# A change to a kernel

A Trainium2 kernel in Tile. Each change is traced through the code before it is run; then its result is given, and at the end why.

## The inputs

From the reference program:

~~~python
D_MODEL = 1024
BATCH = 1
SEQ = 256
DEPTH = 1
CHUNK = 64
GLA_HEADS = 4
GLA_DK = 64
GLA_DV = 128
GLA_GATE_RANK = 16
GLA_TAU = 16.0
ATT_HEADS = 8
ATT_DH = 64
IDX_HEADS = 8
IDX_DH = 32
TOPK_MAX = 256
Q_BLOCK = CHUNK
REL_BUCKETS = 32
REL_MAX_DIST = 128
N_GROUPS = 4
EXPERTS_PER_GROUP = 8
N_EXPERTS = N_GROUPS * EXPERTS_PER_GROUP
EXPERT_TOPK = 2
D_EXPERT = 128
EPS = 1e-6
GLA_QK_W = GLA_HEADS * GLA_DK
GLA_V_W = GLA_HEADS * GLA_DV
ATT_W = ATT_HEADS * ATT_DH
IDX_Q_W = IDX_HEADS * IDX_DH
SPLITS = (GLA_QK_W, GLA_QK_W, GLA_V_W, GLA_V_W, GLA_GATE_RANK, ATT_W, ATT_W, ATT_W, IDX_Q_W, IDX_DH, IDX_HEADS, D_MODEL, D_MODEL)
D_IN = 2 * GLA_QK_W + 2 * GLA_V_W + GLA_GATE_RANK + 3 * ATT_W + IDX_Q_W + IDX_DH + IDX_HEADS + 2 * D_MODEL
HEAD_DIM = 64
N_HEADS_FOX = 8
N_HEADS_DIL = 8
D_FOX = N_HEADS_FOX * HEAD_DIM
D_DIL = N_HEADS_DIL * HEAD_DIM
D_MIX = D_FOX + D_DIL
D_PROJ = 3 * D_FOX + 3 * D_DIL + N_HEADS_FOX
BLOCK = 128
ROPE_THETA = 10000.0
NEG = -1e30
def setup_inputs(seed=0):
    out = dict(first_inputs(seed))
    for name, value in second_inputs(seed + 1).items():
        if name != "x":
            out[name + "_2"] = value
    return out
def setup_inputs(seed=0):
    import zlib
    import numpy as np
    out = dict(_drawn_inputs(seed))
    spreads = {}
    factors = {'g_gla': 3.052,
     'g_q': 8.0,
     'g_k': 4.145,
     'b_re': 8.0,
     'q_norm_fox_2': 4.034,
     'q_norm_dil_2': 3.678,
     'k_norm_dil_2': 3.412,
     'out_norm_fox_2': 10.774,
     'out_norm_dil_2': 11.099,
     'b_router_group_2': 15.439,
     'b_router_expert_2': 27.009,
     'norm_ffn_2': 5.396}
    for name, (base, spread) in spreads.items():
        noise = np.random.default_rng([zlib.crc32(name.encode()), seed]).standard_normal(out[name].shape)
        drawn = base * np.exp(spread * noise) if base else spread * noise
        out[name] = jnp.asarray(drawn.astype(out[name].dtype))
    for name, factor in factors.items():
        out[name] = (out[name] * factor).astype(out[name].dtype)
    return out
~~~

## The kernel

This version passes the check below. Parts that the changes do not touch are left out, as marked.

~~~python
import math
from collections import deque
from contextlib import ExitStack
import ml_dtypes
import numpy as np
import concourse.bass as bass
import concourse.tile as tile
from concourse import mybir
from concourse._compat import with_exitstack
F32 = mybir.dt.float32
F32R = mybir.dt.float32r
BF16 = mybir.dt.bfloat16
# ... lines 13 to 17 left out
P = 128
T = 256
NT = 2
D = 1024
EPS = 1e-6
NEG = -1e30
CAP = 32
# ... lines 25 to 28 left out
WCOLS = 4096
# ... lines 30 to 36 left out
        self.at, self.parts, self.n = {}, [], 0
# ... lines 38 to 42 left out
        self.at[name] = (self.n, a.shape[1])
# ... lines 44 to 49 left out
def t5_bucket(rel):
    half, exact = 16, 8
# ... lines 52 to 61 left out
    def feat(name, shape=(8, P)):
# ... lines 63 to 82 left out
    same = (i[:, None] // 64) == (i[None, :] // 64)
# ... lines 84 to 122 left out
def two_blocks(ctx: ExitStack, tc: tile.TileContext, A: dict, at: dict, out: bass.AP):
    nc = tc.nc
    const = ctx.enter_context(tc.tile_pool(name="const", bufs=1))
    more = ExitStack()
    stream_a = ctx.enter_context(tc.tile_pool(name="stream_a", bufs=1))
    psum = ctx.enter_context(tc.tile_pool(name="psum", bufs=1, space=PSUM))
    slots = deque([(stream_a, N_STREAM)] * N_STREAM)
# ... lines 130 to 132 left out
        for _ in range(n):
            slots.insert(where, (pool, n))
    def keep_stream(where):
        pool = ctx.enter_context(tc.tile_pool(name="stream_k", bufs=1))
# ... lines 137 to 152 left out
    def open_phase(name, level="outer"):
        close_phase(level)
        pools[level] = stacks[level].enter_context(tc.tile_pool(name=name, bufs=1, side="right"))
    def bank(name="ps", bufs=4):
        return psum.tile([P, 512], F32, name=name, tag=name, bufs=bufs)
    def acc():
        return bank("acc", 4)
    def wtile(shape, dt=F32, *, tag, bufs, level=None):
        pool = const if level == "const" else pools[level or "outer"]
        return pool.tile(shape, dt, name=tag, tag=tag, bufs=bufs)
    def t4(shape, dt=F32):
        return wtile(shape, dt, tag="b4", bufs=b4[0], level="mid")
    def t5(shape, dt=F32):
        return wtile(shape, dt, tag="b5", bufs=2, level="misc")
    X = const.tile([P, NT, D], F32, name="X")
    packs = {}
    def load_pack(name, level="const"):
        packs[name] = wtile([P, A[name].shape[1]], tag=name, bufs=1, level=level)
        nc.sync.dma_start(packs[name], A[name])
# ... lines 172 to 174 left out
    for tt in range(NT):
        nc.sync.dma_start(X[:, tt, :], A["x"][0, tt * P:(tt + 1) * P, :])
# ... lines 177 to 179 left out
    open_phase("mix1_b4", "mid")
    open_phase("mix1_aT", "inner")
    open_phase("mix1_misc", "misc")
    b4[0] = 8
    def act_tables(name):
        tc.keep_in_program_order(nc.scalar.preload_act_table_set(name))
    LN_EXP = "natural_log_exp_and_others"
    nc.scalar.preload_act_table_set(LN_EXP)
# ... lines 188 to 197 stand in the diff
            tc.keep_in_program_order(
                nc.tensor.matmul(ps, ones_b, ones_b[:, None, :].to_broadcast([P, 4, P]), start=True, stop=True))
    def stream_tile(dt=F32):
        pool, n = slots.popleft()
        slots.append((pool, n))
        return pool.tile([P, WCOLS], dt, name="w", tag="w", bufs=n)
    def wload(src, off, nk, n, step=8):
        pitch = src.shape[-1]
        w = stream_tile()
        for k in range(0, nk, step):
            m = min(step, nk - k)
            nc.sync.dma_start(w[:, k * n:(k + m) * n],
                              bass.AP(tensor=src.tensor, offset=src.offset + off + k * n, ap=[[pitch, P], [1, m * n]]))
        return w[:, :nk * n].rearrange("p (k n) -> p k n", n=n)
    turn = [0, None, 0]
    def split(v):
        n = 1
        for c in v.shape[1:]:
            n *= c
        r = []
        for tag in ("whi", "wlo"):
            t = wtile([P, 512], F32R, tag=tag, bufs=4)[:, :n]
            r.append(t if len(v.shape) == 2 else t.rearrange("p (k n) -> p k n", n=v.shape[2]))
# ... lines 221 to 223 left out
        with tc.high_priority(offset=SPLIT_AHEAD):
# ... lines 225 to 235 left out
    def tok(tt):
        return slice(tt * P, (tt + 1) * P)
    def gemm_tok(ws, hT, accs, then=None):
        for k in range(8):
# ... lines 240 to 242 left out
            for w, ac in zip(ws, accs):
                wh, wl = split(w[:, k, :])
                products([(ac[tt][:, :w.shape[2]], [h[:, k, tok(tt)] for h in hT], (wh, wl), False, k == 0, k == 7, {})
                          for tt in range(NT)])
    def gemm_feat(w, hT, accs):
        for k in range(8):
            wh, wl = split(w[:, k, :])
            sl = [slice(b * P, (b + 1) * P) for b in range(4)]
            products([(accs[b // 2][:, (b % 2) * T:(b % 2 + 1) * T], (wh[:, sl[b]], wl[:, sl[b]]),
                       [h[:, k, :] for h in hT], True, k == 0 and b % 2 == 0, k == 7, {"skip_group_check": True})
                      for b in range(4)])
    def project(src, c0, ns, hT, then=None, step=8):
        ws = [wload(src, 8 * (c0 + sum(ns[:i])), 8, n, step) for i, n in enumerate(ns)]
        ac = [[acc() for _ in range(NT)] for _ in ns]
        gemm_tok(ws, hT, ac, then)
# ... lines 258 to 264 stand in the diff
        nc.vector.tensor_mul(t, y, y)
        nc.vector.tensor_mul(t, t, v)
        nc.vector.tensor_scalar(t, t, -0.5, 1.5, op0=OP.mult, op1=OP.add)
        nc.vector.tensor_mul(y, y, t)
        return y
    def token_rstd(r):
        ss = wtile([P, 2, NT], tag="ss", bufs=2)
        for c in range(2):
            for tt in range(NT):
                junk = wtile([P, 512], tag="sq", bufs=2, level="const")
                nc.scalar.activation(junk, X[:, tt, c * 512:(c + 1) * 512], AF.Square, accum_out=ss[:, c, tt:tt + 1])
        nc.vector.tensor_add(ss[:, 0], ss[:, 0], ss[:, 1])
        r.append(rsqrt_mean(ss[:, 0], NT, 1.0 / D))
    def to_feat(g):
        hi = wtile([P, 8, T], F32R, tag="aT_hi", bufs=1, level="inner")
        lo = wtile([P, 8, T], F32R, tag="aT_lo", bufs=1, level="inner")
        for kp in range(0, 8, 2):
            ps = bank()
            for tt in range(NT):
                for kk in range(2):
                    nc.tensor.transpose(ps[:, kk * T + tt * P:kk * T + (tt + 1) * P],
                                        X[:, tt, (kp + kk) * P:(kp + kk + 1) * P], ident)
            for kk in range(2):
                k = kp + kk
                s = ps[:, kk * T:(kk + 1) * T]
                nc.scalar.activation(hi[:, k, :], s, AF.Copy, scale=g[:, k:k + 1])
# ... lines 291 to 294 left out
        nc.scalar.activation(dst, src, AF.Copy, scale=s)
    def head_norm(ps2, rstd):
        q = t4([P, NT, 512])
        ss = wtile([P, NT, 8], tag="hss", bufs=2)
        for tt in range(NT):
            sq = wtile([P, 512], tag="sq", bufs=2, level="const")
# ... lines 301 to 303 left out
        for tt in range(NT):
# ... lines 305 to 325 left out
        ps = bank()
# ... lines 327 to 375 left out
    def values(scored, v):
        tt, done, sm = scored
# ... lines 378 to 381 left out
        for b in range(0, len(todo), 4):
            ps = bank()
            for q, ((h, prob, r, s), kt) in enumerate(todo[b:b + 4]):
                nc.tensor.transpose(ps[:, q * P:(q + 1) * P], prob[:, r, s, tok(kt)], ident)
            pT = wtile([P, 512], tag="pT", bufs=2, level="const")
            if b % 8:
                nc.scalar.activation(pT, ps, AF.Copy)
            else:
                nc.vector.tensor_copy(pT, ps)
            for q, ((h, prob, r, s), kt) in enumerate(todo[b:b + 4]):
                nc.tensor.matmul(o[:, h * 64:(h + 1) * 64], pT[:, q * P:(q + 1) * P],
                                 v[:, kt, h * 64:(h + 1) * 64], start=kt == 0, stop=kt == tt)
        on = wtile([P, 512], tag="on", bufs=2, level="const")
        nc.vector.tensor_mul(on.rearrange("p (h d) -> p h d", h=8), o.rearrange("p (h d) -> p h d", h=8),
                             rc[:, :, None].to_broadcast([P, 8, 64]))
        return on
# ... lines 398 to 401 left out
    class Route:
        def __init__(self, g, wr, fast):
            self.fast = fast
            self.w = wtile([P, 8, 36], tag="wrg", bufs=1)
            nc.sync.dma_start(self.w.rearrange("p k n -> p (k n)"), A[wr])
            self.g = con(g)
            self.ss = wtile([P, 2, NT], tag="rss", bufs=1, level="const")
# ... lines 409 to 416 stand in the diff
                tc.keep_in_program_order(
                    nc.gpsimd.tensor_mul(self.w, self.w, self.g[:, :, None].to_broadcast([P, 8, 36])))
            xs = X[:, tt, c * 512:(c + 1) * 512]
            ps = bank()
            for k in range(4):
                nc.tensor.transpose(ps[:, k * P:(k + 1) * P], xs[:, k * P:(k + 1) * P], ident)
            h = wtile([P, 512], tag="pT", bufs=2, level="const")
            nc.vector.tensor_copy(h, ps)
            junk = wtile([P, 512], tag="sq", bufs=2, level="const")
            nc.scalar.activation(junk, xs, AF.Square, accum_out=self.ss[:, c, tt:tt + 1])
            for k in range(4):
# ... lines 428 to 437 stand in the diff
    r_ = []
    w = wload(w_in, 8 * IDX, 8, IDX_W, 2)
    load_pack("m1", "misc")
    ek = t4([P, A["ek"].shape[1]])
    packs["ek"] = ek
    nc.sync.dma_start(ek, A["ek"])
    load_pack("ck")
    before_b = const.tile([P, P], BF16, name="before_b")
    causal_b = const.tile([P, P], BF16, name="causal_b")
    relT = wtile([P, 512], tag="sq", bufs=2, level="const")
    dram = ctx.enter_context(tc.tile_pool(name="scratch", bufs=1, space=bass.MemoryType.DRAM))
    rel_d = dram.tile([8, 512], F32, name="rel_d")
    relB = wtile([P, 8, T], tag="relB", bufs=1, level="misc")
    a2 = [acc(), acc()]
# ... lines 452 to 454 left out
    ki = wtile([P, NT, 4, 32], tag="ki", bufs=1, level="misc")
    wi = wtile([P, NT, 8], tag="wi", bufs=1, level="misc")
    for tt in range(NT):
# ... lines 458 to 462 left out
    for tt in range(NT):
        ps = bank()
# ... lines 465 to 469 left out
    for tt in range(NT):
        Kn = P * (tt + 1)
        sc = wtile([P, T], tag="score", bufs=2, level="misc")
# ... lines 473 to 488 left out
        for _ in range(8):
# ... lines 490 to 492 left out
        mk = wtile([P, T], BF16, tag="selmask", bufs=2, level="misc")
# ... lines 494 to 496 left out
    ps = bank()
# ... lines 498 to 509 left out
        ps = bank()
# ... lines 511 to 513 left out
    nc.gpsimd.tensor_copy(before_b, con("before"))
# ... lines 515 to 522 left out
    for tt in range(NT):
        scaled(vb[:, tt, :], a2[tt], rstd[:, tt:tt + 1])
    attT = [t4([P, 4, T], F32R) for _ in range(2)]
    for tt in range(NT):
        on = values(scores(tt, qTd, kTd, add_sel, add_rel, neg_max), vb)
# ... lines 528 to 532 left out
    for tt in range(NT):
# ... lines 534 to 537 left out
    ps = bank()
    for tt in range(NT):
# ... lines 540 to 543 left out
    for tt in range(NT):
        nc.tensor.matmul(zp[:, tt * T:(tt + 1) * T], alrT[:17, tok(tt)], con("wa2")[:17, :], start=True, stop=True)
    la = wtile([P, NT, 256], tag="la", bufs=1, level="misc")
    e = wtile([P, 512], tag="sq", bufs=2, level="const")
# ... lines 548 to 555 left out
    for tt in range(NT):
        nc.tensor.matmul(dp[:, tt * T:(tt + 1) * T], con("after"), la[:, tt, :], start=True, stop=True)
    ed = wtile([P, 512], tag="sq", bufs=2, level="const")
# ... lines 559 to 562 left out
    for tt in range(NT):
# ... lines 564 to 568 left out
        for tt in range(NT):
# ... lines 570 to 574 left out
    ps = bank()
    for pair in range(2):
        for tt in range(NT):
# ... lines 578 to 582 left out
    for tt in range(NT):
        scaled(vg[:, tt, :], a2[tt], rstd[:, tt:tt + 1])
    U = [bank() for _ in range(2)]
    for tt in range(NT):
# ... lines 587 to 604 left out
    for tt in range(NT):
# ... lines 606 to 613 left out
    for r in range(2):
        sq = wtile([P, 512], tag="sq", bufs=2, level="const")
# ... lines 616 to 622 left out
    for tt in range(NT):
        og = wtile([P, 512], tag="on", bufs=2, level="const")
# ... lines 625 to 635 left out
    for tt in range(NT):
        nc.gpsimd.tensor_mul(diag[:, tok(tt)], ident, rstd[:, tt:tt + 1].to_broadcast([P, P]))
    ps = bank()
# ... lines 639 to 661 left out
    route = Route("g_ffn", "wr1", True)
    wo.append(wload(A["w_out"], WCOLS, 8, 512))
    def xh(tt, c):
        return X[:, tt, c * 512:(c + 1) * 512]
    def mixed(b):
        ps = bank()
# ... lines 668 to 672 left out
        mm = wtile([P, 2, T], tag="on", bufs=2, level="const")
# ... lines 674 to 679 left out
    def out_step(c, b, xo):
        wh, wl = split(wo[c][:, b, :])
        products([(xo[tt], (mh[:, b, tok(tt)], ml[:, b, tok(tt)]), (wh, wl), False, b == 0, b == 7, {})
                  for tt in range(NT)])
    xo = [[acc() for _ in range(NT)] for _ in range(2)]
    for b in range(8):
        mixed(b)
    close_phase("mid")
    route.room()
# ... lines 689 to 691 left out
    for b in range(8):
        out_step(1, b, xo[1])
        if b == 1:
            for tt in range(NT):
                nc.vector.tensor_add(xh(tt, 0), xh(tt, 0), xo[0][tt])
        if b == 3:
            route.part(0, 0)
        if b == 5:
            route.part(1, 0)
    for tt in range(NT):
        nc.vector.tensor_add(xh(tt, 1), xh(tt, 1), xo[1][tt])
        route.part(tt, 1)
    def moe(route, gI, br, wgate, wup, wdown, wlast, F, final, total):
        lp, ss, gI = route.lp, route.ss, con(gI)
        nc.vector.tensor_add(ss[:, 0], ss[:, 0], ss[:, 1])
        rstd = rsqrt_mean(ss[:, 0], NT, 1.0 / D)
# ... lines 708 to 716 stand in the diff
        R = range(NT)
        L, v4, eq, em, mk = (small(n, NT, c) for n, c in (("L", 36), ("v4", 4), ("eq", 4), ("em", 32), ("mk", 32)))
        gm, m4 = (small(n, NT, 1) for n in ("gm", "m4"))
        m8, mr = (small(n, NT, 8) for n in ("m8", "mr"))
        nc.gpsimd.memset(mr, 3e38)
        for tt in R:
            nc.vector.scalar_tensor_tensor(L[:, tt], lp[:, tt * 36:(tt + 1) * 36], rstd[:, tt:tt + 1], con(br),
                                           op0=OP.mult, op1=OP.add)
        nc.vector.reduce_max(gm, L[:, :, :4], axis=AX.X)
        nc.vector.tensor_tensor(eq, L[:, :, :4], gm.to_broadcast([P, NT, 4]), op=OP.is_equal)
        nc.vector.tensor_mul(eq, eq, con("rev4")[:, None, :].to_broadcast([P, NT, 4]))
        nc.vector.reduce_max(m4, eq, axis=AX.X)
        nc.vector.tensor_tensor(v4, eq, m4.to_broadcast([P, NT, 4]), op=OP.is_lt)
        nc.vector.scalar_tensor_tensor(em.rearrange("p t (g e) -> p t g e", g=4),
                                       v4[:, :, :, None].to_broadcast([P, NT, 4, 8]), NEG,
                                       L[:, :, 4:].rearrange("p t (g e) -> p t g e", g=4), op0=OP.mult, op1=OP.add)
        for tt in R:
            nc.vector.max(out=m8[:, tt], in_=em[:, tt])
        nc.vector.tensor_copy(mr[:, :, :2], m8[:, :, :2])
        for tt in R:
            nc.vector.match_replace(out=mk[:, tt], in_to_replace=mr[:, tt], in_values=em[:, tt], imm_value=-3e38)
        nc.vector.tensor_scalar(Ab, mk, -2e38, None, op0=OP.is_lt)
        pp = bank()
# ... lines 740 to 744 left out
        nc.tensor.matmul(pp[:, 64:96], ones_b, Ab[:, 1, :], start=False, stop=True)
        nc.vector.scalar_tensor_tensor(pos, Ab, -4096.0, pp[:, :64].rearrange("p (t e) -> p t e", t=2),
                                       op0=OP.mult, op1=OP.add)
# ... lines 748 to 754 stand in the diff
            return S
        keep_warm(4)
        S0 = select(0)
        n1 = F * 8 // 1024
        n2 = F // 128
        per = 2 * n1 + n2
        pieces = LAST_COLUMNS if n2 == 1 else tuple((r, 1) for r in range(n2))
        def wload_columns(c):
            w, r = stream_tile(), []
            for h, n in pieces:
                v = w[:, h * 1024:(h + n) * 1024]
                nc.sync.dma_start(v, bass.AP(tensor=wlast.tensor, offset=wlast.offset + c * P * WCOLS + h * 1024,
                                             ap=[[WCOLS, P], [1, n * 1024]]))
                r.append(v.rearrange("p (e n) -> p e n", e=4))
            return r
        def chunk(what, g, c):
            if what == 2 and g == 7:
                return wload_columns(c)
            src = (wgate, wup, wdown)[what]
            w = stream_tile()
# ... lines 775 to 780 stand in the diff
            if g < 8:
                order.append((0, g, 0))
            if g:
                order += [(2, g - 1, c) for c in range(n2)]
# ... lines 785 to 787 left out
        def fetch(n):
            while len(ready) < min(n, len(order)):
                if not final and len(ready) == len(order) - N_STREAM - 1:
                    shut_stream()
                ready.append(chunk(*order[len(ready)]))
        def take(*what):
            i = order.index(what)
# ... lines 795 to 801 stand in the diff
            nc.scalar.activation(j4[:, tt], L[:, tt, :4], AF.Exp, bias=ng[:, tt], accum_out=gs[:, tt])
            nc.scalar.activation(j8[:, tt, :2], m8[:, tt, :2], AF.Exp, bias=nm[:, tt], accum_out=den[:, tt])
            nc.scalar.activation(ex[:, tt], em[:, tt], AF.Exp, bias=nm[:, tt])
# ... lines 805 to 807 left out
        for tt in R:
            nc.vector.scalar_tensor_tensor(cw[:, tt, :, 1:], Ab[:, tt].rearrange("p (g e) -> p g e", e=4), f[:, tt],
                                           ex[:, tt].rearrange("p (g e) -> p g e", e=4), op0=OP.mult, op1=OP.mult)
            nc.vector.tensor_copy(cw[:, tt, :, 0], rstd[:, tt:tt + 1].to_broadcast([P, 8]))
        most = small("most_f", 1)
        nc.vector.reduce_max(most, pp[:, 64:96], axis=AX.X)
        most_i = wtile([P, 1], I32, tag="most", bufs=1)
        nc.vector.tensor_copy(most_i, most)
        def overflow():
# ... lines 817 to 850 stand in the diff
                        if n2 > 1:
                            v = v[:, :, :, bass.ds(s, 1)]
# ... lines 853 to 896 stand in the diff
                for i, (h, tt) in enumerate(todo):
                    nc.tensor.matmul(ps[:, kk * n:(kk + 1) * n], h[:, tt, kp + kk, :],
                                     S[:, tt].rearrange("p e s -> p (e s)"), start=i == 0, stop=i == len(todo) - 1)
            k = kp % (8 // gn)
            nc.vector.tensor_mul(XT[kp * gn // 8][:, k:k + 2, :], ps[:, :2 * n].rearrange("p (k s) -> p k s", k=2),
# ... lines 902 to 916 stand in the diff
            nc.vector.tensor_mul(sc[:, 1:2], sc[:, 1:2], sc[:, 0:1])
            return ST, sc
        def combine(g, ST, yp, col, n):
            yh, yl = (wtile([P, 512], F32R, tag=tag, bufs=2, level="const")[:, :n] for tag in ("sq", "on"))
# ... lines 921 to 931 stand in the diff
            hid = wtile([P, n2, P], tag="on", bufs=2, level="const")
            nc.vector.scalar_tensor_tensor(hid.rearrange("s c p -> s p c"),
                                           gu[1][:, :F].rearrange("s (p c) -> s p c", c=n2), sc[:, 1:2],
# ... lines 935 to 941 stand in the diff
            nc.scalar.activation(t[:, :n2].rearrange("p c s -> p (c s)"), ps[:, :F], AF.Copy)
            return t
        def down(g, hT_, ST):
# ... lines 945 to 951 stand in the diff
                    for hf in range(2):
                        for j in range(4):
# ... lines 954 to 975 stand in the diff
                overflow()
# ... lines 977 to 989 stand in the diff
                        k = c * kn + kk
                        if i == 0 and fresh and k % 2 == 0 and k < 6:
                            gather(XT, S, k + 2)
                        for j in range(4):
                            mm = nc.tensor.matmul(gu[i][32 * j:32 * j + 32, :F],
                                             XT[k * gn // 8][:, k % (8 // gn), (g % gn) * P + 32 * j:(g % gn) * P + 32 * j + 32],
                                             w[:, j, kk * F:(kk + 1) * F], start=k == 0, stop=k == 7)
                        if i == 0 and c == 0 and kk == kn // 2 - 1 and last:
                            hT_ = turned(last[0])
                    if i == 0 and c == 0 and last:
                        down(g - 1, hT_, last[1])
# ... lines 1001 to 1006 stand in the diff
        down(7, turned(last[0]), last[1])
        if not final:
            more.close()
    moe(route, "g_ffn_i", "br1", A["w_gate"], A["w_up"], A["w_down"], A["w_last"], 128, False, 9)
    open_phase("mix2")
    open_phase("mix2_b4", "mid")
    open_phase("mix2_in", "inner")
# ... lines 1014 to 1019 stand in the diff
    r_ = []
    def add_dil(dst, ps, prs, r, tt, Kn):
        nc.vector.tensor_add(dst, ps, con("ln")[:, None, T - Kn:].to_broadcast([P, len(prs), Kn]))
    def rope_tables(g):
        C = wtile([P, NT, 64], tag="ropeC", bufs=2, level="inner")
        S = wtile([P, NT, 64], tag="ropeS", bufs=2, level="inner")
        cos, sin = (con(n).rearrange("p (t d) -> p t d", t=2) for n in ("cos", "sin"))
        for hf in range(2):
# ... lines 1028 to 1030 left out
            nc.gpsimd.tensor_mul(S[:, :, hf * 32:hf * 32 + 32], sin, go)
        nc.gpsimd.tensor_scalar_mul(S[:, :, :32], S[:, :, :32], -1.0)
        return C, S
    def rope(q, g):
        C, S = rope_tables(g)
        r = t4([P, NT, 512])
        for tt in range(NT):
# ... lines 1038 to 1040 left out
            for hf in range(2):
                nc.vector.tensor_mul(u[:, :, hf * 32:hf * 32 + 32], qv[:, :, 32 - hf * 32:64 - hf * 32],
                                     S[:, tt, None, hf * 32:hf * 32 + 32].to_broadcast([P, 8, 32]))
# ... lines 1044 to 1059 left out
    for tt in range(NT):
# ... lines 1061 to 1067 left out
        junk = wtile([P, 512], tag="sq", bufs=2, level="const")
        feat_split(on, dst, tt, g)
        nc.scalar.activation(junk, on, AF.Square, accum_out=ss[:, tt:tt + 1])
    for tt in range(NT):
        on = values(scores(tt, qTr, kTr, None, add_dil, neg_max), vd)
# ... lines 1073 to 1100 left out
    def add_fox(o, hs, tt, Kn):
        for s, h in enumerate(hs):
            nc.tensor.matmul(o[:, s, :], sel_b[:96, h, :], cb[:96, :Kn], start=s == 0, stop=False,
                             skip_group_check=True)
# ... lines 1105 to 1117 left out
    for tt in range(NT):
        scaled(va[:, tt, :], a2[tt], rstd[:, tt:tt + 1])
    wo2 = [wload(A["w_out_2"], (1 - i) * WCOLS, 4, D) for i in range(2)]
    close_phase("inner")
    route = Route("n_ffn", "wr2", False)
    open_stream(2, 3)
    foxT = [wtile([P, 4, T], F32R, tag="foxT", bufs=2) for _ in range(2)]
    fss = wtile([P, NT], tag="dss", bufs=2)
    def out_part(w, src, tts):
        xo = {(tt, c): acc() for tt in tts for c in range(2)}
        for c in range(2):
            for k in range(4):
                wh, wl = split(w[:, k, c * 512:(c + 1) * 512])
                products([(xo[tt, c], [x[:, k, tok(tt)] for x in src], (wh, wl), False, k == 0, k == 3, {})
                          for tt in tts])
        return xo
    def add_out(xo, rs):
        for (tt, c), a in xo.items():
            nc.vector.scalar_tensor_tensor(xh(tt, c), a, rs[:, tt:tt + 1], xh(tt, c), op0=OP.mult, op1=OP.add)
    on = values(scored[1], va)
    out_branch(on, foxT, fss, 1, con("gof"))
    add_out(out_part(wo2[0], dilT, (0, 1)), rsd)
# ... lines 1140 to 1146 stand in the diff
        xo = out_part(wo2[1], foxT, (tt,))
# ... lines 1148 to 1154 stand in the diff
    at = {n: (k, *v) for k, p in packs.items() for n, v in p.at.items()}
    arrays = {"x": a["x"], **{k: p.array() for k, p in packs.items()}}
    i = np.arange(P)
    sel = ((i[:, None] % 32) == np.arange(8)[None, :]) & (i[:, None] < 96)
    arrays["selrow"] = np.repeat(sel, P, 1).astype(ml_dtypes.bfloat16)
    arrays["wr1"] = router(a["w_rg"], a["w_re"].reshape(D, 32))
    arrays["wr2"] = router(a["w_router_group_2"], a["w_router_expert_2"].reshape(4, D, 8).transpose(1, 0, 2).reshape(D, 32))
    for n, k in (("w_in", 8), ("w_br_gla", 4), ("w_br_att", 4), ("w_out", 8), ("w_in_2", 8)):
        arrays[n] = by_column(a[n][0], k, LOADS[n])
# ... lines 1164 to 1171 stand in the diff
    w = a["w_down_2"][0, 28:].reshape(4, P, 4, 4, 256)
    arrays["w_last_2"] = np.ascontiguousarray(w.transpose(3, 1, 2, 0, 4)).reshape(4, P, WCOLS)
    return arrays, at
def kernel(**inputs):
# ... lines 1176 to 1179 left out
    arrays, at = prepare(inputs)
    nc = _bacc.Bacc("TRN2", target_bir_lowering=False, num_devices=1)
    A = {n: nc.dram_tensor(n, v.shape, _mybir.dt.from_np(v.dtype), kind="ExternalInput").ap()
         for n, v in arrays.items()}
    out = nc.dram_tensor("out", (1, T, D), F32, kind="ExternalOutput").ap()
    with _tile.TileContext(nc) as tc:
        two_blocks(tc, A, at, out)
    r = _run(nc, [arrays], core_ids=[0])
    return r.results[0]["out"]
~~~

## The check

Each version is built for the chip and then run in the instruction-level simulator with its race detector on. The run must end, and the outputs must be finite and agree with the reference within bounds. A version can fail by a data race, a semaphore race, a deadlock, NaN or inf, wrong values, a read of memory that it has not written, or a refusal by the build. The simulator fills memory that was never written with NaN and refuses most reads of bytes that still belong to an earlier tile. Tile gives a tile its slot at its first write; tiles of one tag take their slots in the order in which the code first writes them, while other ready work may be reordered; a deadlock over slots is found when the kernel is built. The race detector takes semaphore waits and drains, with what follows from them, as order. Queue order serves between TensorE's matmuls and transposes, except in the row-tile case below; on another engine it does not order a compute instruction's write after an earlier compute instruction's read, whatever the distance. It also counts as data races, when nothing orders them, two engines on one PSUM bank and 32-partition quadrant, reads included; two matmuls from different row tiles of one tiling mode into one bank and quadrant; and two Pool instructions in which different Q7 cores both read or both write the same 16 partitions, the cores being counted from each operand's start partition. A wait on an engine's compute instruction covers its earlier compute instructions. Most reads of SBUF or PSUM bytes last written under another tensor's name are refused, padding included.

## Change 1, to the kernel above

~~~diff
--- before.py
+++ after.py
@@ -188,10 +188,13 @@
     ident = con("ident")
     ones_b = const.tile([P, P], BF16, name="ones_b")
     nc.gpsimd.memset(ones_b, 1.0)
-    ident_b = const.tile([P, P], BF16, name="ident_b")
-    nc.gpsimd.tensor_copy(ident_b, ident)
-    ones = const.tile([P, P], F32, name="ones")
-    nc.gpsimd.memset(ones, 1.0)
+    def mixer_constants():
+        i = wtile([P, P], BF16, tag="ident_b", bufs=1, level="mid")
+        nc.gpsimd.tensor_copy(i, ident)
+        o = wtile([P, P], F32, tag="ones", bufs=1, level="mid")
+        nc.gpsimd.memset(o, 1.0)
+        return i, o
+    ident_b, ones = mixer_constants()
     def keep_warm(n):
         ps = acc()
         for _ in range(n):
@@ -258,7 +261,7 @@
         return ac if len(ns) > 1 else ac[0]
     def rsqrt_mean(ss, n, scale):
         v, y, t = (wtile([P, 16], tag=tag, bufs=b, level="const")[:, :n]
-                   for tag, b in (("rs_v", 4), ("rs_y", 10), ("rs_t", 4)))
+                   for tag, b in (("rs_v", 2), ("rs_y", 10), ("rs_t", 2)))
         nc.vector.tensor_scalar(v, ss, scale, EPS, op0=OP.mult, op1=OP.add)
         nc.scalar.activation(y, v, AF.Ln)
         nc.scalar.activation(y, y, AF.Exp, scale=-0.5)
@@ -409,8 +412,7 @@
             self.lp, self.first = None, True
         def room(self):
             pool = more.enter_context(tc.tile_pool(name="routed", bufs=1))
-            names = ("H_hi", "H_lo") if self.fast else ("H",)
-            self.H = [pool.tile([P, NT, 8, P], F32R if self.fast else F32, name=n, tag=n, bufs=1) for n in names]
+            self.H = [pool.tile([P, NT, 8, P], F32R, name=n, tag=n, bufs=1) for n in ("H_hi", "H_lo")]
         def part(self, tt, c):
             if self.lp is None:
                 self.lp = bank()
@@ -428,10 +430,10 @@
                 nc.tensor.matmul(self.lp[:, tt * 36:(tt + 1) * 36], h[:, k * P:(k + 1) * P], self.w[:, 4 * c + k, :],
                                  start=self.first, stop=c == 1 and k == 3, skip_group_check=True)
                 self.first = False
-            xv = xs.rearrange("p (q k) -> p k q", k=8)
-            hs = [t[:, tt, :, c * 64:(c + 1) * 64] for t in self.H]
-            nc.scalar.activation(hs[0], xv, AF.Copy)
             if self.fast:
+                xv = xs.rearrange("p (q k) -> p k q", k=8)
+                hs = [t[:, tt, :, c * 64:(c + 1) * 64] for t in self.H]
+                nc.scalar.activation(hs[0], xv, AF.Copy)
                 nc.gpsimd.tensor_sub(hs[1], xv, hs[0].bitcast(F32))
     w_in = A["w_in"]
     hT = to_feat(con("g_mix"))
@@ -708,9 +710,10 @@
         open_phase("moe")
         if len(slots) < total:
             open_stream(total - len(slots), len(slots))
-        H = route.H
-        def small(name, *shape):
-            return wtile([P, *shape], tag=name, bufs=1)
+        H = route.H if route.fast else [X.rearrange("p t (k c) -> p t k c", k=8)]
+        one = 2 if route.fast else 1
+        def small(name, *shape, of=None):
+            return wtile([P, *shape], tag=of or name, bufs=1)
         cw = wtile([P, NT, 8, 5], tag="cw", bufs=1)
         pos = wtile([P, NT, 32], tag="pos", bufs=1)
         Ab = wtile([P, NT, 32], BF16, tag="Ab", bufs=1)
@@ -748,7 +751,7 @@
         gn = 2 if route.fast else 1
         def select(q):
             n = 4 * gn
-            S = wtile([P, NT, n, CAP], F32R if route.fast else F32, tag="S", bufs=2)
+            S = wtile([P, NT, n, CAP], F32R if route.fast else F32, tag="S", bufs=one)
             for tt in R:
                 nc.vector.tensor_tensor(S[:, tt], pos[:, tt, n * q:n * q + n, None].to_broadcast([P, n, CAP]),
                                         con("iota")[:, None, :].to_broadcast([P, n, CAP]), op=OP.is_equal)
@@ -775,6 +778,8 @@
             nc.sync.dma_start(w, bass.AP(tensor=src.tensor,
                                          offset=src.offset + (g * src.shape[1] + c) * P * WCOLS,
                                          ap=[[WCOLS, P], [1, WCOLS]]))
+            if what == 2 and n2 > 1:
+                return [w[:, c_ * 1024:(c_ + 1) * 1024].rearrange("p (e n) -> p e n", e=4) for c_ in range(n2)]
             return w.rearrange("p (e n) -> p e n", e=4)
         order = []
         for g in range(9):
@@ -795,7 +800,7 @@
             fetch(i + 1)
             return ready[i]
         ng, nm, gs, den, f = (small(n, NT, 1) for n in ("ng", "nm", "gs", "den", "f"))
-        j4, j8, ex = (small(n, NT, c) for n, c in (("j4", 4), ("j8", 8), ("ex", 32)))
+        j4, j8, ex = (small(n, NT, c, of=o) for n, c, o in (("j4", 4, "v4"), ("j8", 8, "mr"), ("ex", 32, "mk")))
         nc.vector.tensor_scalar_mul(ng, gm, -1.0)
         nc.vector.tensor_scalar_mul(nm, m8[:, :, 0:1], -1.0)
         for tt in R:
@@ -817,34 +822,35 @@
             count = nc.values_load(most_i[0:1, 0:1], min_val=0, max_val=T,
                                    skip_runtime_bounds_check_because="at most one slot for each token")
             with tc.If(count > CAP):
-                over = wtile([P, NT, 32], tag="over", bufs=1)
+                over = small("over", NT, 32, of="em")
                 nc.vector.tensor_scalar(over, pos, float(CAP - 4096) - 0.5, None, op0=OP.is_gt)
                 for tt in R:
                     ov = over[:, tt].rearrange("p (g e) -> p g e", e=4)
                     nc.vector.tensor_mul(ov, ov, cw[:, tt, :, 1:])
                     nc.vector.tensor_scalar_mul(over[:, tt], over[:, tt], rstd[:, tt:tt + 1])
-                XD = [wtile([P, 4, T], tag="XT", bufs=2) for _ in range(2)]
-                for kp in range(0, 8, 2):
-                    ps = bank()
-                    h = H[0][:, :, kp:kp + 2, :]
-                    if len(H) > 1:
-                        h = wtile([P, 512], tag="sq", bufs=2, level="const").rearrange("p (t k c) -> p t k c", t=2, k=2)
-                        nc.vector.tensor_add(h, H[0][:, :, kp:kp + 2, :].bitcast(F32), H[1][:, :, kp:kp + 2, :].bitcast(F32))
-                    for kk in range(2):
-                        for tt in R:
-                            nc.tensor.transpose(ps[:, kk * T + tt * P:kk * T + (tt + 1) * P], h[:, tt, kk], ident)
-                    for kk in range(2):
-                        k = kp + kk
-                        nc.vector.tensor_scalar_mul(XD[k // 4][:, k % 4, :], ps[:, kk * T:(kk + 1) * T], gI[:, k:k + 1])
                 W = [wtile([P, 512], tag=tag, bufs=2, level="const") for tag in ("sq", "sq", "pT", "pT")]
                 hs = wtile([P, 512], tag="on", bufs=2, level="const")[:, :P]
-                hT_ = wtile([P, T], tag="ST", bufs=3)
+                hT_ = wtile([P, T], tag="ST", bufs=1 + one)
                 ce = wtile([P, NT], tag="ce", bufs=1)
                 kn = 1024 // F
                 m = min(kn, 4)
                 def part(w, flat, off, ap):
                     nc.gpsimd.dma_start(w, bass.AP(tensor=flat.tensor, offset=flat.offset + off, ap=ap))
-                def hidden_part(g, j, s):
+                def turned_in(tts, XD):
+                    for kp in range(0, 8, 2):
+                        ps = misc()
+                        h = H[0][:, :, kp:kp + 2, :]
+                        if len(H) > 1:
+                            h = wtile([P, 512], tag="sq", bufs=2, level="const").rearrange("p (t k c) -> p t k c", t=2, k=2)
+                            nc.vector.tensor_add(h, H[0][:, :, kp:kp + 2, :].bitcast(F32),
+                                                 H[1][:, :, kp:kp + 2, :].bitcast(F32))
+                        n = len(tts) * P
+                        for kk in range(2):
+                            for i, tt in enumerate(tts):
+                                nc.tensor.transpose(ps[:, kk * n + i * P:kk * n + (i + 1) * P], h[:, tt, kk], ident)
+                        for kk in range(2):
+                            nc.vector.tensor_scalar_mul(XD(kp + kk), ps[:, kk * n:(kk + 1) * n], gI[:, kp + kk:kp + kk + 1])
+                def hidden_part(g, j, s, tts, XD):
                     for i, src in enumerate((wgate, wup)):
                         v = src[bass.ds(g, 1)].rearrange("g c p (e k s f) -> (g c p) e k s f", e=4, k=kn, f=P)
                         v = v[:, bass.ds(j, 1)]
@@ -853,44 +859,56 @@
                         for k in range(0, 8, m):
                             part(W[2 * i + k // 4][:, k % 4 * P:(k % 4 + m) * P].rearrange("p (k f) -> p k f", k=m),
                                  v, (k // kn) * P * WCOLS + k % kn * F, [[WCOLS, P], [F, m], [1, P]])
-                    for tt in R:
-                        pg = bank()
+                    for i, tt in enumerate(tts):
+                        pg = misc()
                         for q in range(2):
                             for k in range(8):
-                                nc.tensor.matmul(pg[:, q * P:(q + 1) * P], XD[k // 4][:, k % 4, tok(tt)],
+                                nc.tensor.matmul(pg[:, q * P:(q + 1) * P], XD(k)[:, i * P:(i + 1) * P],
                                                  W[2 * q + k // 4][:, k % 4 * P:(k % 4 + 1) * P],
                                                  start=k == 0, stop=k == 7)
                         nc.scalar.activation(hs, pg[:, :P], AF.Silu, scale=rstd[:, tt:tt + 1])
                         nc.vector.scalar_tensor_tensor(hs, hs, ce[:, tt:tt + 1], pg[:, P:2 * P],
                                                        op0=OP.mult, op1=OP.mult)
-                        pt = bank()
+                        pt = held[2] if final else bank()
                         nc.tensor.transpose(pt[:, :P], hs, ident)
                         nc.vector.tensor_copy(hT_[:, tok(tt)], pt[:, :P])
-                    v = wdown[bass.ds(g, 1)].rearrange("g c (s p) (e n) -> g c s p e n", s=n2, e=4)
-                    v = v[:, :, :, :, bass.ds(j, 1)]
                     if n2 > 1:
-                        v = v[:, :, bass.ds(s, 1)]
-                    for c in range(2):
-                        for r in range(n2):
-                            n = P // n2
-                            part(W[c][r * n:(r + 1) * n], v, r * (n // n2) * WCOLS + c * 512,
-                                 [[WCOLS, n // n2], [P * WCOLS, n2], [1, 512]] if n2 > 1
-                                 else [[WCOLS, P], [1, 512]])
-                    for tt in R:
+                        v = wdown[bass.ds(g, 1)].rearrange("g q (s p) (c e n) -> g q s p c e n", s=n2, c=n2, e=4)
+                        v = v[:, :, bass.ds(s, 1), :, :, bass.ds(j, 1)]
+                        for q in range(4):
+                            part(W[q // 2][:, q % 2 * 256:q % 2 * 256 + 256], v, q * P * WCOLS,
+                                 [[WCOLS, P // n2], [1024, n2], [1, 256]])
+                    else:
+                        v = wdown[bass.ds(g, 1)].rearrange("g c p (e n) -> (g c p) e n", e=4)[:, bass.ds(j, 1)]
                         for c in range(2):
-                            py = bank()
-                            nc.tensor.matmul(py, hT_[:, tok(tt)], W[c], start=True, stop=True)
-                            nc.vector.tensor_add(xh(tt, c), xh(tt, c), py)
-                with tc.For_i(0, 8, 1) as g:
-                    with tc.For_i(0, 4, 1) as j:
-                        nc.vector.tensor_copy(ce, over[:, :, bass.ds(g * 4 + j, 1)].rearrange("p t o -> p (t o)"))
-                        if n2 > 1:
-                            with tc.For_i(0, n2, 1) as s:
-                                hidden_part(g, j, s)
-                        else:
-                            hidden_part(g, j, 0)
+                            part(W[c], v, c * 512, [[WCOLS, P], [1, 512]])
+                    for tt in tts:
+                        for c in range(2):
+                            if final:
+                                nc.tensor.matmul(total_[tt][c], hT_[:, tok(tt)], W[c], start=False, stop=True,
+                                                 skip_group_check=True)
+                            else:
+                                py = bank()
+                                nc.tensor.matmul(py, hT_[:, tok(tt)], W[c], start=True, stop=True)
+                                nc.vector.tensor_add(xh(tt, c), xh(tt, c), py)
+                for tts in ((0, 1),) if route.fast else ((0,), (1,)):
+                    if route.fast:
+                        xd = [wtile([P, 4, T], tag="XT", bufs=2) for _ in range(2)]
+                        XD = lambda k: xd[k // 4][:, k % 4]
+                    else:
+                        xd = wtile([P, 8, P], tag="XT", bufs=1)
+                        XD = lambda k: xd[:, k]
+                    turned_in(tts, XD)
+                    with tc.For_i(0, 8, 1) as g:
+                        with tc.For_i(0, 4, 1) as j:
+                            nc.vector.tensor_copy(ce, over[:, :, bass.ds(g * 4 + j, 1)].rearrange("p t o -> p (t o)"))
+                            if n2 > 1:
+                                with tc.For_i(0, n2, 1) as s:
+                                    hidden_part(g, j, s, tts, XD)
+                            else:
+                                hidden_part(g, j, 0, tts, XD)
         def gather(XT, S, kp):
-            ps = bank()
+            ps = misc(gn == 1)
             n = gn * P
             for kk in range(2):
                 todo = [(h, tt) for tt in R for h in H]
@@ -902,15 +920,15 @@
                                  gI[:, kp:kp + 2, None].to_broadcast([P, 2, n]))
         def scatter(g, S):
             es = slice(4 * (g % gn), 4 * (g % gn) + 4)
-            ps = bank()
+            ps = misc()
             for tt in R:
                 nc.tensor.transpose(ps[:, tok(tt)], S[:, tt, es].rearrange("p e s -> p (e s)").bitcast(F32), ident)
             for tt in R:
                 nc.tensor.matmul(ps[:, T:T + 5], S[:, tt, es].rearrange("p e s -> p (e s)").bitcast(F32),
                                  cw[:, tt, g], start=tt == 0, stop=tt == NT - 1)
-            ST = wtile([P, T], F32R, tag="ST", bufs=3)
+            ST = wtile([P, T], F32R, tag="ST", bufs=1 + one)
             nc.scalar.activation(ST, ps[:, :T], AF.Copy)
-            sc = wtile([P, 8], tag="sc", bufs=3)
+            sc = wtile([P, 8], tag="sc", bufs=1 + one)
             nc.vector.tensor_copy(sc[:, 0:1], ps[:, T:T + 1])
             nc.vector.tensor_mul(sc[:, 4:8], ps[:, T + 1:T + 5], con("owner"))
             nc.vector.reduce_sum(sc[:, 1:2], sc[:, 4:8], axis=AX.X)
@@ -921,11 +939,16 @@
             nc.scalar.activation(yh, yp[:, :n], AF.Copy)
             nc.vector.tensor_sub(yl, yp[:, :n], yh.bitcast(F32))
             for tt in R:
-                ps = bank()
+                if final:
+                    ps = total_[tt][col // 512][:, col % 512:col % 512 + n]
+                else:
+                    ps = bank()[:, :n]
                 for i, y in enumerate((yh, yl)):
-                    nc.tensor.matmul(ps[:, :n], ST[:, tok(tt)], y, start=i == 0, stop=i == 1)
+                    nc.tensor.matmul(ps, ST[:, tok(tt)], y, start=i == 0 and (not final or (g == 0 and col % 512 == 0)),
+                                     stop=i == 1, skip_group_check=final)
                 xs = X[:, tt, col:col + n]
-                nc.vector.tensor_add(xs, xs, ps[:, :n])
+                if not final or g == 7:
+                    nc.vector.tensor_add(xs, xs, ps)
                 if final and g == 7:
                     (nc.scalar if col >= 768 else nc.gpsimd).dma_start(out[0, tok(tt), col:col + n], xs)
         def hidden(gu, sg, sc):
@@ -935,7 +958,7 @@
                                            sg[:, :F].rearrange("s (p c) -> s p c", c=n2), op0=OP.mult, op1=OP.mult)
             return hid
         def turned(hid):
-            ps = bank()
+            ps = misc()
             for c in range(n2):
                 nc.tensor.transpose(ps[:, c * P:(c + 1) * P], hid[:, c, :], ident)
             t = wtile([P, 4, P], tag="pT", bufs=2, level="const")
@@ -945,7 +968,15 @@
             def step(yp, j, c, w):
                 js = slice(32 * j, 32 * j + 32)
                 nc.tensor.matmul(yp[js], hT_[:, c, js], w, start=c == 0, stop=c == n2 - 1)
-            if g < 7:
+            if n2 > 1:
+                for q in range(4):
+                    w = take(2, g, q)
+                    yp = down_room()
+                    for c in range(n2):
+                        for j in range(4):
+                            step(yp[:, :256], j, c, w[c][:, j])
+                    combine(g, ST, yp, q * 256, 256)
+            elif g < 7:
                 yp = [acc() for _ in range(2)]
                 for c in range(n2):
                     w = take(2, g, c)
@@ -954,22 +985,29 @@
                             step(yp[hf], j, c, w[:, j, hf * 512:(hf + 1) * 512])
                 for hf in range(2):
                     combine(g, ST, yp[hf], hf * 512, 512)
-            elif n2 == 1:
+            else:
                 for (h, n), w in zip(pieces, take(2, g, 0)):
                     yp = acc()
                     for j in range(4):
                         step(yp[:, :256 * n], j, 0, w[:, j])
                     combine(g, ST, yp, h * 256, 256 * n)
-            else:
-                for q in range(4):
-                    w = take(2, g, q)
-                    yp = acc()
-                    for c in range(n2):
-                        for j in range(4):
-                            step(yp[:, :256], j, c, w[c][:, j])
-                    combine(g, ST, yp, q * 256, 256)
         kn = 1024 // F
         last = None
+        total_ = [[acc() for _ in range(2)] for _ in R] if final else None
+        held = [bank() for _ in range(4)] if final else None
+        turn_ = [0]
+        def misc(half=False):
+            if not final:
+                return bank()
+            if not half:
+                return held[3]
+            turn_[0] ^= 256
+            return held[3][:, turn_[0]:turn_[0] + 256]
+        def down_room():
+            if not final:
+                return acc()
+            turn_.append(256 - turn_.pop() if len(turn_) > 1 else 0)
+            return held[2][:, turn_[1]:turn_[1] + 256]
         S_next = S0
         for g in range(8):
             if g == 4:
@@ -977,13 +1015,13 @@
             fresh = g % gn == 0
             if fresh:
                 S = S_next
-                XT = [wtile([P, 8 // gn, gn * P], tag="XT", bufs=2) for _ in range(gn)]
+                XT = [wtile([P, 8 // gn, gn * P], tag="XT", bufs=one) for _ in range(gn)]
                 gather(XT, S, 0)
-            if g % gn == gn - 1 and g < 7:
+            if route.fast and g % gn == gn - 1 and g < 7:
                 S_next = select((g + 1) // gn)
             gu = []
             for i in range(2):
-                gu.append(acc())
+                gu.append(held[i] if final else acc())
                 for c in range(n1):
                     w = take(i, g, c)
                     for kk in range(kn):
@@ -1001,6 +1039,8 @@
                 if i == 0:
                     with tc.issue_after(mm.ins):
                         ST, sc = scatter(g, S)
+                    if not route.fast and g < 7:
+                        S_next = select(g + 1)
                     sg = wtile([P, 512], tag="sq", bufs=2, level="const")
                     nc.scalar.activation(sg[:, :F], gu[0][:, :F], AF.Silu, scale=sc[:, 0:1])
             last = (hidden(gu, sg, sc), ST)
@@ -1014,6 +1054,7 @@
     b4[0] = 6
     turn[2] = 2
     load_pack("m2", "mid")
+    ident_b, ones = mixer_constants()
     act_tables(LN_EXP)
     w_in2 = A["w_in_2"]
     hT = to_feat(con("n_mix"))
@@ -1140,7 +1181,6 @@
     on = values(scored[0], va)
     out_branch(on, foxT, fss, 0, con("gof"))
     close_phase("mid")
-    route.room()
     open_stream(1, len(slots))
     for tt in (1, 0):
         rsf = rsqrt_mean(fss[:, tt:tt + 1], 1, 1.0 / 512)
@@ -1148,7 +1188,7 @@
         for c in range(2):
             nc.vector.scalar_tensor_tensor(xh(tt, c), xo[tt, c], rsf, xh(tt, c), op0=OP.mult, op1=OP.add)
             route.part(tt, c)
-    moe(route, "n_ffn_i", "br2", A["w_gate_2"], A["w_up_2"], A["w_down_2"], A["w_last_2"], 512, True, 10)
+    moe(route, "n_ffn", "br2", A["w_gate_2"], A["w_up_2"], A["w_down_2"], A["w_last_2"], 512, True, 11)
 def prepare(inputs):
     a = {k: np.ascontiguousarray(v) for k, v in inputs.items()}
     packs = tables(a)
@@ -1164,8 +1204,14 @@
     arrays["w_out_2"] = np.concatenate([by_column(h, 4, (D,)) for h in a["w_out_2"].reshape(2, 512, D)], 1)
     for x in ("", "_2"):
         for n in ("w_gate", "w_up", "w_down"):
-            w = a[n + x].reshape(8, 4, P, -1, 1024)
-            arrays[n + x] = np.ascontiguousarray(w.transpose(0, 3, 2, 1, 4)).reshape(8, -1, P, WCOLS)
+            w = a[n + x]
+            if x and n == "w_down":
+                w = w.reshape(8, 4, P, 4, 4, 256).transpose(0, 4, 2, 3, 1, 5)
+            else:
+                if x:
+                    w = w.reshape(32, 8, P, -1).swapaxes(1, 2)
+                w = w.reshape(8, 4, P, -1, 1024).transpose(0, 3, 2, 1, 4)
+            arrays[n + x] = np.ascontiguousarray(w).reshape(8, -1, P, WCOLS)
     w = a["w_down"][0, 28:].reshape(4, P, D)
     arrays["w_last"] = np.concatenate([w[:, :, h * 256:(h + n) * 256].transpose(1, 0, 2).reshape(P, -1)
                                        for h, n in LAST_COLUMNS], 1)[None]
~~~

### Trace

1. Hunks in order.
   - `ident_b` and `ones` move from `const` to the "mid" pool.
   - `rs_v` and `rs_t` drop from 4 to 2 bufs.
   - `Route.room` serves only the fast route, and `part` writes H only when fast.
   - H becomes a view of X in the second `moe`; `small` gets tag sharing.
   - S, XT, ST and sc get fewer bufs.
   - `chunk` returns four views for second-block down weights.
   - j4, j8, ex and over share tags v4, mr, mk and em.
   - `overflow` is restructured.
   - gather, scatter, turned, combine and down use `misc`, `held`, `down_room` and `total_`.
   - `select(g + 1)` moves behind scatter.
   - `mixer_constants()` is repeated for mix2.
   - The second `route.room()` goes, the gain becomes "n_ffn", stream total is 11.
   - `prepare` relays the `_2` expert weights.

2. Are the moved constants alive where read? `open_phase("mix1_b4", "mid")` precedes the first call, and `open_phase("mix2_b4", "mid")` the second. Rebinding gives closures the new tiles, each written by GpSimd before use. In `moe` the printed lines use `ident` and `ones_b`, both const. Lines 740 to 744 are left out. Every printed reader is covered.

3. Halved `rs_v` and `rs_t`: v and t are last read inside `rsqrt_mean`, and only y is returned. Two slots rotate freely.

4. Does the feature order agree now that H is X? Old H used `(q k)`, feature q*8+k. The view is `(k c)`, feature k*128+c. The new `w.reshape(32, 8, P, -1).swapaxes(1, 2)` puts feature k*128+p at partition p, index k. With F=512, reshape to (8,4,P,4,1024) gives two k per chunk, and `kn` = 2 matches. For the gain, `self.g` multiplies `self.w` against transposes of `xs[:, k*P:...]`, so "n_ffn" has the same order. Route first reads it in `part`, after `close_phase("mid")`, so it is likely not a mid-level table. Consistent.

5. Is X changed before its last gather? In the final block `if not final or g == 7` guards the add; `down(7)` follows all of group 7's gathers. Overflow adds into `total_`, not X. The gathered data stays original.

6. Down weights. Array axes are (g,e,p,c,q,n), transposed by (0,4,2,3,1,5) to (g,q,p,c,e,n). `chunk` cuts column block c_ of 1024 and reads `(e n)`. `w_last_2` has the same q,p,c,e,n order. `hidden` orders the width as `(p c)`, f = 4p+c. For q=0, c=0..3, j=0..3 each `w[c][:, j]` is [128,256], matching `yp[:, :256]`.

7. Overflow down weights: for s=1 the hidden slice is f=128..255, i.e. p=32..63 with all c. The view `(s p)` selects those 32 rows. The AP `[[WCOLS, 32], [1024, 4], [1, 256]]` walks p then c, so row is 4p'+c. W[0] gets q 0 and 1, W[1] gets 2 and 3, matching `total_[tt][c]`. Right.

8. PSUM count in the final block: acc 4 = `total_`, ps 4 = `held`. Is another `acc()` or `bank()` called afterwards? gu uses held[0], held[1]; `down_room` held[2]; gather, scatter and turned held[3]; overflow uses `misc`, held[2], `total_`. The `acc()` calls in `down` lie under n2 == 1. `keep_warm(4)` comes before the loop. lp is last read for L, and pp by `most`, both before the loop. Slots go at first write, so held waits for them only. No cycle.

9. Written bits in `total_`. At g=0, col 0, i=0 start is true: the output covers 128 partitions, so the bank's four quadrants are cleared. Column 256 has start false with clear bits, so it overwrites. i=1 adds. g=1..7 add, since the bits are set. col 512 and 768 repeat this in the other bank. By the Trainium skill's PSUM page a matmul without `first_mm` does exactly this. Could q=1 issue before q=0? They share one bank of one tensor, and code order with bank-level dependencies keeps them; TensorE writes land in issue order. Group checks are skipped with `skip_group_check=final`.

10. Half banks. `down_room` gives offsets 0, 256, 0, 256. A start in held[2] clears bits of the other half, whose group is complete; data stays. `misc(True)` alternates 256, 0; each gather fills 2*128 columns, one group finished before the next starts. Does a PE write collide with ACT or DVE reading the other half? Both halves are slices of one tile, and same-bank pairs of two engines within a tensor are serialized. The 32-partition outputs are column tiles with K=128, so no row tiles meet.

11. Slots with one buffer. S(g) is read by gathers up to k=6 and by `scatter`, all traced before `select(g + 1)`; gather(g+1) follows it. XT(g) at g=1 is first written after group 0's i=1 matmuls, which need nothing from XT(1). No circle.

12. ST and sc with 2: `down(g - 1)` inside i=0, c=0 reads ST(g-1) before scatter(g). At g=4 overflow, ST(3) holds one slot and `hT_` the other; ST(2) was finished by down(2). sc(g) is read by `hidden(g)`. On "on", hid(3) holds one and hs one.

13. Fast overflow: W is now made before `turned_in`, which takes h from "sq" with 2 bufs. Do two W tiles block it? W is first written by `part` within the loops, after all four h, so h gets slots first and frees them. XT there has 2 slots, two tiles. In the final case xd for tts=(1,) follows the reads of (0,).

14. Overflow accumulates into `total_` with start false at g=4; groups 0 to 2 have set all bits. held[2] has been evacuated by combine(2). pg's second start clears bits of a completed half only.

15. Shared small tags: v4 is last read for em, mr by match_replace, mk by Ab, em by ex. The new tiles are written later and read only where written. DVE and ACT are synchronised by Tile.

16. Space: one more stream tile costs 16384 bytes. Freed: H 8192, XT 4096, S 1024, ST 1024, sc 32, over 256, ex 256, j4 32, j8 64, ident_b 256, ones 512, rs 256: 16000. The net growth is 384 bytes. The full total cannot be formed, as table widths and N_STREAM are left out.

17. Forecast: no fault follows from the printed lines. The riskiest new access is `total_` accumulated across eight groups with one start per bank; `start=i == 0 and (not final or (g == 0 and col % 512 == 0))` closes it. What remains open is the 384 bytes. The version is expected to pass.

Verdict before the run: it passes the check (chance of passing: 77 in 100).

### Result

The version passed the check. It also gave the right result on a Trainium2 chip.

## Why change 1 passed

A near version deadlocked:

~~~text
DeadlockException: Deadlock detected!
Tile on_3163 (needed by I-3162, BassTileConditionalBlock from kernel.py::821) is waiting for a slot of tag 'on' (without tag= or offset=, a tile's tag is its name) of pool 'const' (bufs=2); only 1 of that tag's slots is held (by on_3153), but this control-flow block can't start until as many are free as its body uses.
Tile w_3730 (needed by I-3731, InstDMACopy from kernel.py::775) is waiting for a slot of tag 'w' (without tag= or offset=, a tile's tag is its name) of pool 'stream_k' (bufs=1); all of that tag's slots are held by w_3314.
[cut]
~~~

From that version to this one (the hunks that bear on the fault; 5 others are left out):

~~~diff
--- before.py
+++ after.py
@@ -820,5 +823,5 @@
                                    skip_runtime_bounds_check_because="at most one slot for each token")
             with tc.If(count > CAP):
-                over = wtile([P, 512], tag="on", bufs=2, level="const")[:, :64].rearrange("p (t e) -> p t e", t=NT)
+                over = small("over", NT, 32, of="em")
                 nc.vector.tensor_scalar(over, pos, float(CAP - 4096) - 0.5, None, op0=OP.is_gt)
                 for tt in R:
~~~

The place that could most easily have broken is the `overflow()` block at g == 4. When it is due, `last` still holds `hid` of group 3, a tile of tag "on" (2 slots). Its reader, `turned(last[0])`, is coded after the block, inside group 4's i = 0 loop.

The block's body may therefore use only one "on" slot, and it does: `hs`. `over` takes its slot elsewhere: `over = small("over", NT, 32, of="em")`. The tile `em` is last read by the `ex` activation, before the block.

The near version made `over` another `wtile([P, 512], tag="on", bufs=2, level="const")`. With `hs`, the body then needed two "on" slots. The message says only one is held, by `on_3153` (likely group 3's `hid`), but the block cannot start until as many are free as its body uses. That release sits behind the block, so the wait is circular. The rule comes from the message.

The line about `w_3730` and `w_3314` is likely a follow-on, since the readers that free weight tiles also come after the block. Before the change `over` had its own tag, which protected it. The near version reached no chip; this one gave the right result there.

The trace in hindsight. The forecast was right. Step 12 decided it: `On "on", hid(3) holds one and hs one`, with step 15 on `em` being last read by `ex`. It did not state the message's rule that this conditional block needs as many "on" slots free at its start as its body uses; the count meets it anyway.

The recount in step 16 holds: 16384 - 16000 = 384 bytes. The total could not be formed, so the build settles that doubt. Step 4's claim that the gain table is not mid-level was inferred, with the pack contents left out. Step 2 left lines 740 to 744 open. The run settles both.

To carry over. When a scratch tile inside a `tc.If` body moves to a shared tag, count every slot of that tag the whole body uses and add the other tiles still held whose release sits behind the block; the sum must fit the tag's bufs.
